# A change to a kernel

A Trainium2 kernel in Tile for eight cores. Each change is traced through the code before it is run; then its result is given, and at the end why.

## The inputs

From the reference program:

~~~python
D_MODEL = 1024
BATCH = 1
SEQ = 1024
DEPTH = 1
DIFF_HEADS = 4
DIFF_HEAD_DIM = 64
DIFF_VAL_DIM = 2 * DIFF_HEAD_DIM
RET_HEADS = 4
RET_KEY_DIM = 64
RET_VAL_DIM = 128
D_FF = 256 * ((8 * D_MODEL // 3 + 255) // 256)
CONV_WIDTH = 3
Q_BLOCK = 128
RET_CHUNK = 128
NORM_EPS = 1e-6
SUBLN_EPS = 1e-5
SPLIT_SIZES = (
    DIFF_HEADS * DIFF_HEAD_DIM,
    DIFF_HEADS * DIFF_HEAD_DIM,
    DIFF_HEADS * DIFF_HEAD_DIM,
    DIFF_HEADS * DIFF_HEAD_DIM,
    DIFF_HEADS * DIFF_VAL_DIM,
    RET_HEADS * RET_KEY_DIM,
    RET_HEADS * RET_KEY_DIM,
    RET_HEADS * RET_VAL_DIM,
    RET_HEADS * RET_VAL_DIM,
    D_MODEL,
    D_MODEL,
)
D_IN = sum(SPLIT_SIZES)
kernel_name = 'hybrid_diffattn_retention_convffn'
_drawn_inputs = setup_float32
def setup_float32(seed: int = 0) -> dict:
    key = jax.random.key(0)
    ks = jax.random.split(key, 20)
    L, D, F = DEPTH, D_MODEL, D_FF
    nrm = lambda k, shape, fan: jax.random.normal(k, shape, jnp.float32) * (fan ** -0.5)
    gain = lambda k, shape: 1.0 + 0.02 * jax.random.normal(k, shape, jnp.float32)
    return {
        'x': jax.random.normal(ks[0], (BATCH, SEQ, D), jnp.float32),
        'g_mix': gain(ks[1], (L, D)),
        'w_in': nrm(ks[2], (L, D, D_IN), D),
        'lam_q1': 0.1 * jax.random.normal(ks[3], (L, DIFF_HEAD_DIM), jnp.float32),
        'lam_k1': 0.1 * jax.random.normal(ks[4], (L, DIFF_HEAD_DIM), jnp.float32),
        'lam_q2': 0.1 * jax.random.normal(ks[5], (L, DIFF_HEAD_DIM), jnp.float32),
        'lam_k2': 0.1 * jax.random.normal(ks[6], (L, DIFF_HEAD_DIM), jnp.float32),
        'g_diff_sub': gain(ks[7], (L, DIFF_VAL_DIM)),
        'w_diff_proj': nrm(ks[8], (L, DIFF_HEADS * DIFF_VAL_DIM, D), DIFF_HEADS * DIFF_VAL_DIM),
        'w_ret_proj': nrm(ks[9], (L, RET_HEADS * RET_VAL_DIM, D), RET_HEADS * RET_VAL_DIM),
        'w_out': nrm(ks[10], (L, D, D), D),
        'g_ffn': gain(ks[11], (L, D)),
        'w_up': nrm(ks[12], (L, D, 2 * F), D),
        'conv_w': nrm(ks[13], (L, CONV_WIDTH, 2 * F), CONV_WIDTH),
        'conv_b': 0.01 * jax.random.normal(ks[14], (L, 2 * F), jnp.float32),
        'w_down': nrm(ks[15], (L, F, D), F),
        'g_final': gain(ks[16], (D,)),
    }
def setup_float32(seed=0):
    import zlib
    import numpy as np
    out = dict(_drawn_inputs(seed))
    spreads = {}
    factors = {'lam_q1': 4.679,
     'lam_k1': 3.392,
     'lam_q2': 8.0,
     'g_diff_sub': 6.256,
     'g_ffn': 4.07,
     'conv_b': 8.0,
     'g_final': 2.861}
    for name, (base, spread) in spreads.items():
        noise = np.random.default_rng([zlib.crc32(name.encode()), seed]).standard_normal(out[name].shape)
        drawn = base * np.exp(spread * noise) if base else spread * noise
        out[name] = __import__('jax').numpy.asarray(drawn.astype(out[name].dtype))
    for name, factor in factors.items():
        out[name] = (out[name] * factor).astype(out[name].dtype)
    return out
def setup_inputs():
    return {k: jnp.asarray(v).astype(jnp.bfloat16) for k, v in setup_float32(0).items()}
~~~

## The kernel

This version passes the check below. Parts that the changes do not touch are left out, as marked.

~~~python
import math
from contextlib import ExitStack
import numpy as np
from concourse import bass, mybir
from concourse.bass import Dst, Src
from concourse.bass import RemoteDMATransfer as Transfer
from concourse.libnrt import get_dma_mask_from_physical, logical_to_physical_core_id
from concourse.masks import make_identity
BF = mybir.dt.bfloat16
F32 = mybir.dt.float32
ACT = mybir.ActivationFunctionType
ALU = mybir.AluOpType
ENG = mybir.EngineType
GROUPS = [list(range(8))]
F = 2816
FH = F // 2
NF = FH // 128
LAM_INIT = 0.8 - 0.6 * math.exp(-0.3 * 0)
BIG = 1.0e30
K = 1024
SYNC = mybir.DependencyInfo(mybir.DependencyClass.Sync, mybir.DependencyReason.DATA)
def input_shard_spec():
    return {"w_down": (None, "hbm", None)}
def core_table():
    t = np.zeros((8, 8), np.float32)
    for r in range(8):
        h, p = r // 2, r % 2
        shift = 128.0 * (2 * p - 1)
        lg = math.log(1.0 - 2.0 ** (-5.0 - h))
        t[r, :5] = shift, -shift, -(2.0 ** (-8.0 * (h + 1.0) / 4)), lg, lg * shift
    return t
def phys(arm, r):
    return logical_to_physical_core_id(
        arm.logical - arm.logical % 8 + r, arm.node_id_4, trn_type="TRN2"
    )
def engines(arm, r, n=16):
    m = get_dma_mask_from_physical(arm.pa.phys, phys(arm, r))
    return sum(1 << e for e in [e for e in range(16) if m >> e & 1][:n])
def split_engines(arm, ranks, per):
    taken, out = 0, {}
    for r in sorted(ranks, key=lambda r: (bin(engines(arm, r)).count("1"), r)):
        free = engines(arm, r) & ~taken
        mine = [e for e in range(16) if free >> e & 1][:per]
        assert len(mine) == per
        out[r] = sum(1 << e for e in mine)
        taken |= out[r]
    return out
def kernel(tc, ins, outs):
    nc = tc.nc
    PE, DVE, SC, GP = nc.tensor, nc.vector, nc.scalar, nc.gpsimd
    x = ins["x"][0]
    out = outs[0][0]
    pid = nc.sync.partition_id()
# ... lines 54 to 56 left out
    with ctx:
        cons = ctx.enter_context(tc.sbuf_pool(name="cons", bufs=1))
        big = ctx.enter_context(tc.sbuf_pool(name="big", bufs=1))
        def at(shape, name, off):
            return big.tile(shape, BF, name=name, offset=off)
        wg = at([128, 8, 2, 512], "wg", 0)
        wdr = at([128, 2, 4, 512], "wdr", 16 * K)
        wo = at([128, 8, 1024], "wo", 24 * K)
        FG = [(0, 3), (3, 6), (6, 9), (9, 11)]
# ... lines 66 to 76 left out
        xT = xall[:, 4:8, :].rearrange("q a n -> q (a n)").rearrange("q (k n) -> q k n", k=8)
        fin = xall
        scal = cons.tile([128, 8], F32, name="scal")
        ident = cons.tile([128, 128], BF, name="ident")
        onesf = cons.tile([128, 128], F32, name="onesf")
        nhalf = cons.tile([128, 8], F32, name="nhalf")
        gtile = cons.tile([128, 128], BF, name="gtile")
        gT = cons.tile([128, 16], F32, name="gT")
        gfin = cons.tile([128, 1024], BF, name="gfin")
        gsub = cons.tile([128, 128], BF, name="gsub")
        lams = cons.tile([128, 4, 64], BF, name="lams")
        lamn = cons.tile([128, 1], F32, name="lamn")
        ctile = cons.tile([128, 128], BF, name="ctile")
        cT = cons.tile([128, 88], F32, name="cT")
        xm = cons.tile([128, 2, 1024], BF, name="xm")
        xTm = cons.tile([128, 8, 2, 128], BF, name="xTm")
        pk = cons.tile([128, 2048], BF, name="pk")
        par = cons.tile([128, 2048], BF, name="par")
        bias = cons.tile([128, 2, 512], F32, name="bias")
        dec = cons.tile([128, 2, 512], F32, name="dec")
        recv = cons.tile([128, 2, 4, 2, 128], BF, name="recv")
        mpar = cons.tile([128, 4, 128], BF, name="mpar")
        h2cat = cons.tile([128, 8, 260], BF, name="h2cat")
        halo = cons.tile([128, 2, 8, 2], BF, name="halo")
        zhalo = cons.tile([128, 8, 2], BF, name="zhalo")
        prt = cons.tile([128, 1024], BF, name="prt")
        x2 = cons.tile([128, 1024], F32, name="x2")
        table = nc.inline_tensor(core_table(), name="core_table")
        coll = ctx.enter_context(
            tc.collective(
                replica_groups=GROUPS,
                shared_outs=[
                    t[:] for t in (par, recv, mpar, h2cat, halo, prt, fin)
                ],
                sems=16,
# ... lines 112 to 116 left out
        att = late.enter_context(tc.sbuf_pool(name="att", bufs=1))
        ps = late.enter_context(tc.psum_pool(name="ps", bufs=2))
        S2 = lambda: ps.tile([128, 2, 512], F32, name="S2")
        A1 = lambda: ps.tile([128, 512], F32, name="a1")
        TR = lambda: ps.tile([128, 8, 128], BF, name="tr")
        TO = lambda: ps.tile([128, 512], F32, name="tr")
        def send(fn):
            for arm in tc.SwitchCoreId([ENG.Pool], n=128):
                fn(arm, arm.logical % 8)
        def to_partner(dst, src, sem):
            send(
                lambda arm, r: coll.remote_dma(
                    dst, src, remote_sem=sem, pid=phys(arm, r ^ 1) % 8,
                    routing_id=arm.pa.rid, dma_engine_mask=engines(arm, r ^ 1),
                )
            )
            coll.wait_inc(sem, 16, acquire=[dst])
        ctx.enter_context(
            tc.manual_schedule(
                engines={ENG.PE, ENG.DVE, ENG.Activation, ENG.Pool, ENG.SP}
            )
        )
        wk = ins["w_in"][0].rearrange("(k q) n -> q k n", q=128)
        recent = []
        def ld(dst, src, depth=8):
            d = nc.sync.dma_start(out=dst, in_=src)
            if len(recent) >= depth:
                tc.add_manual_dep(d.ins, recent[-depth].ins.name, SYNC, reason="pace")
            recent.append(d)
        nc.scalar.dma_start(
            out=gtile[0:8, :], in_=ins["g_mix"][0].rearrange("(k q) -> k q", q=128)
        )
        nc.scalar.dma_start(
            out=gtile[8:16, :], in_=ins["g_ffn"][0].rearrange("(k q) -> k q", q=128)
        )
        def load_x(i):
            ld(xo[i], x[bass.ds(p * 128 + i * 256, 128), :])
        def load_w(dst, base, n):
            ld(dst, wk[:, :, bass.ds(h * n + base, n)])
        load_x(0)
        ld(scal[:], table[bass.ds(pid, 1), :].to_broadcast([128, 8]))
# ... lines 158 to 164 left out
        load_w(wV[:, 0], 1024, 128)
        load_w(wkr[:, :, 0, :], 1536, 64)
        load_w(wkr[:, :, 1, :], 1792, 64)
        for j, n in enumerate(("lam_q1", "lam_k1", "lam_q2", "lam_k2")):
            ld(lams[:, j, :], ins[n][0:1, :].to_broadcast([128, 64]))
        ld(gsub[:], ins["g_diff_sub"][0:1, :].to_broadcast([128, 128]))
        load_w(wV[:, 1], 2048, 128)
        ld(xm[:, 1, :], x[bass.ds(pid * 128, 128), :])
        ld(xm[:, 0, :], x[bass.ds(h * 256 + 128 - p * 128, 128), :])
        load_w(wV[:, 2], 2560, 128)
        for g in range(2):
            for k in range(0, 8, 2):
                ld(
                    wg[:, k : k + 2, g, :],
                    wk[:, k : k + 2, bass.ds(p * 512 + 3072 + 1024 * g, 512)],
                    5,
                )
        ld(gfin[:], ins["g_final"][:].unsqueeze(0).to_broadcast([128, 1024]), 5)
        for z, n in ((1, "w_ret_proj"), (0, "w_diff_proj")):
            v = ins[n][0].rearrange("(k q) n -> q k n", q=128)
            for k in (0, 2):
                ld(wdr[:, z, k : k + 2, :], v[:, k : k + 2, bass.ds(p * 512, 512)], 5)
        for half in range(2):
            off = p * 512 if half == 0 else 512 - p * 512
            v = ins["w_out"][0][bass.ds(off, 512), :].rearrange("(k q) n -> q k n", q=128)
            for k in range(4):
                ld(wo[:, 4 * half + k, :], v[:, k, :], 5)
        for j in range(3):
            for g in range(2):
                ld(
                    ctile[22 * j + 11 * g : 22 * j + 11 * g + 11, :],
                    ins["conv_w"][0, j, bass.ds(p * FH + g * F, FH)].rearrange(
                        "(f q) -> f q", q=128
                    ),
                )
        for g in range(2):
            ld(
                ctile[66 + 11 * g : 77 + 11 * g, :],
                ins["conv_b"][0, bass.ds(p * FH + g * F, FH)].rearrange("(f q) -> f q", q=128),
            )
        wuv = ins["w_up"][0].rearrange("(k q) n -> q k n", q=128)
        for gi, (a, b) in enumerate(FG):
            for g in range(2):
                for k in range(0, 8, 4):
                    ld(
                        wup[gi][:, k : k + 4, g, :],
                        wuv[:, k : k + 4, bass.ds(p * FH + g * F + a * 128, (b - a) * 128)],
                        5,
                    )
        make_identity(nc, ident[:])
        GP.memset(nhalf[:], -0.5)
        GP.memset(onesf[:], 1.0)
        dist = att.tile([128, 2, 512], F32, name="sb", bufs=2)
        GP.iota(
            dist[:], pattern=[[0, 2], [-256, 4], [-1, 128]], base=768, channel_multiplier=1,
            allow_small_or_imprecise_dtypes=True,
# ... lines 221 to 227 left out
        gps = ps.tile([128, 128], BF, name="tr")
        PE.transpose(gps[:, 0:16], gtile[0:16, :], ident[0:16, 0:16])
        DVE.tensor_copy(gT[:], gps[:, 0:16])
        def gTb(j):
            return gT[:, j : j + 4].unsqueeze(2).to_broadcast([128, 4, 128])
        DVE.tensor_scalar(dist[:, 1, :], dist[:, 1, :], scal[:, 0:1], None, ALU.add)
        msk = att.tile([128, 2, 512], F32, name="sb", bufs=2)
        DVE.tensor_scalar(msk[:], dist[:], 0.0, -BIG, ALU.is_lt, ALU.mult)
        junk = att.tile([128, 1024], BF, name="junk")
        def rstd(dst, mean, eps, extra=None):
            ms = att.tile([128, 4], F32, name="ms", bufs=4)
            c = mean.shape[-1]
            GP.tensor_scalar(ms[:, :c], mean, 1.0, eps, ALU.mult, ALU.add)
            if extra is not None:
                GP.tensor_tensor(ms[:, :c], ms[:, :c], extra, ALU.add)
            GP.tensor_tensor(dst, ms[:, :c], nhalf[:, :c], ALU.pow)
        r4 = att.tile([128, 4], F32, name="r4")
        r4h = att.tile([128, 4], F32, name="r4h")
        ss4 = att.tile([128, 4], F32, name="ss4")
        diag = att.tile([128, 4, 128], F32, name="A", bufs=2)
        RB = att.tile([128, 512], F32, name="RB")
        kps, qps = A1(), A1()
        Rps = S2()
        wqkf = wqk[:].rearrange("q k s n -> q k (s n)")
        wkrf = wkr[:].rearrange("q k s n -> q k (s n)")
        def evac_xT(t, dst, j):
            for half in range(2):
                DVE.tensor_tensor(
                    dst(4 * half), t[:, 4 * half : 4 * half + 4, :], gTb(j + 4 * half), ALU.mult
                )
        def xpose(i):
            t = TR()
            for k in range(8):
                PE.transpose(t[:, k, :], xo[i][:, k * 128 : (k + 1) * 128], ident[:])
            SC.activation(junk[:], xo[i], ACT.Square, scale=1.0 / 32, accum_out=ss4[:, i : i + 1])
            rstd(r4[:, i : i + 1], ss4[:, i : i + 1], 1e-6)
            GP.tensor_scalar(diag[:, i, :], ident[:], r4[:, i : i + 1], None, ALU.mult)
            evac_xT(t, lambda k: xT[:, k : k + 4, i * 128 : (i + 1) * 128], 0)
        def kmm(i):
            for k in range(8):
                PE.matmul(
                    kps[:, i * 128 : (i + 1) * 128], wqkf[:, k, 128:256],
                    xT[:, k, i * 128 : (i + 1) * 128], start=(k == 0), stop=(k == 7),
                )
        def rmm(i):
            PE.matmul(
                Rps[:, 0, i * 128 : (i + 1) * 128], onesf[:], diag[:, i, :], start=True, stop=True
            )
        def rcopy(a, b):
            SC.copy(RB[:, a * 128 : b * 128], Rps[:, 0, a * 128 : b * 128])
        def kevac(a, b):
            s = slice(a * 128, b * 128)
            DVE.scalar_tensor_tensor(pk[:, s], kps[:, s], 0.125, RB[:, s], ALU.mult, ALU.mult)
# ... lines 281 to 284 left out
        kmm(1)
        rmm(0)
        xpose(3)
        kmm(2)
        rmm(1)
        kmm(3)
        rmm(2)
        rcopy(0, 3)
        qT = att.tile([128, 512], BF, name="qT")
        qrT = att.tile([64, 512], BF, name="qrT")
        for k in range(4):
            PE.matmul(qps[:], wqkf[:, k, 0:128], xT[:, k, :], start=(k == 0), stop=False)
        rmm(3)
        rcopy(3, 4)
        kevac(0, 3)
        kevac(3, 4)
        to_partner(par[:, 0:512], pk[:, 0:512], s_k)
        for k in range(4, 8):
            PE.matmul(qps[:], wqkf[:, k, 0:128], xT[:, k, :], start=False, stop=(k == 7))
        DVE.tensor_tensor(qT[:], qps[:], RB[:], ALU.mult)
        DVE.tensor_scalar(r4h[:], r4[:], 0.5, None, ALU.mult)
        DVE.scalar_tensor_tensor(bias[:], dist[:], scal[:, 2:3], msk[:], ALU.mult, ALU.add)
        def rows(ps_t, s, blocks):
            for i in blocks:
                for k in range(8):
                    PE.matmul(
                        ps_t[:, i * 128 : (i + 1) * 128], xT[:, k, i * 128 : (i + 1) * 128],
                        wV[:, s, k, :], start=(k == 0), stop=(k == 7),
                    )
        def row_evac(dst, ps_t, r):
            DVE.tensor_tensor(
                dst.rearrange("q (i n) -> q i n", i=4),
                ps_t[:].rearrange("q (i n) -> q i n", i=4),
                r[:].unsqueeze(2).to_broadcast([128, 4, 128]),
                ALU.mult,
            )
        kv = (pk, par)
        VA, KR, VR = 512, 1024, 1536
        sp, nmx, P, sums, rc, ncf, Am, oT = {}, {}, {}, {}, {}, {}, {}, {}
        def s_mm(i, s):
            n = (i + 1) * 128
            sp[i, s] = S2()
            for c in range(2):
                PE.matmul(
                    sp[i, s][:, c, 0:n], qT[64 * s : 64 * s + 64, i * 128 : (i + 1) * 128],
                    kv[c][64 * s : 64 * s + 64, 0:n], start=True, stop=True,
                )
        def s_max(i, s):
            n = (i + 1) * 128
            sb = att.tile([128, 2, 512], F32, name="sb", bufs=2)
            nmx = att.tile([128, 1], F32, name="nmx", bufs=4)
            DVE.tensor_tensor_reduce(
                out=sb[:, :, 0:n], in0=sp[i, s][:, :, 0:n], in1=bias[:, :, 512 - n : 512],
                scale=-1.0, scalar=3.0e38, op0=ALU.add, op1=ALU.min, accum_out=nmx[:],
            )
            if s == 0:
                sums[i] = att.tile([128, 2], F32, name="sums", bufs=3)
            P[i, s] = att.tile([128, 2, 512], BF, name=f"P{s}", bufs=2)
            SC.activation(
                P[i, s][:, :, 0:n], sb[:, :, 0:n], ACT.Exp, bias=nmx[:], scale=-1.0,
                accum_out=sums[i][:, s : s + 1],
            )
        def s_mix(i):
            n = (i + 1) * 128
            rc[i] = att.tile([128, 2], F32, name="rc", bufs=3)
            ncf = att.tile([128, 1], F32, name="ncf", bufs=2)
            DVE.reciprocal(rc[i][:], sums[i][:])
            DVE.tensor_scalar(ncf[:], sums[i][:, 0:1], lamn[:], rc[i][:, 1:2], ALU.mult, ALU.mult)
            Am[i] = att.tile([128, 2, 512], BF, name="A", bufs=2)
            DVE.scalar_tensor_tensor(
                Am[i][:, :, 0:n], P[i, 1][:, :, 0:n], ncf[:], P[i, 0][:, :, 0:n],
                ALU.mult, ALU.add,
            )
        def a_v(i):
            m = 2 * (i + 1)
            t = TR()
            aT = att.tile([128, 8, 128], BF, name="aT", bufs=2)
            for mm in range(m):
                c, j = divmod(mm, i + 1)
                PE.transpose(t[:, mm, :], Am[i][:, c, j * 128 : (j + 1) * 128], ident[:])
            SC.copy(aT[:, 0:m, :], t[:, 0:m, :])
            o = TO()
            for mm in range(m):
                c, j = divmod(mm, i + 1)
                PE.matmul(
                    o[:, 0:128], aT[:, mm, :], kv[c][:, VA + j * 128 : VA + (j + 1) * 128],
                    start=(mm == 0), stop=(mm == m - 1),
                )
            oT[i] = o
        def a_norm(i):
            o = oT[i]
            sq = att.tile([128, 1], F32, name="dsq", bufs=2)
            rn = att.tile([128, 1], F32, name="drn", bufs=2)
            an = att.tile([128, 128], BF, name="an", bufs=2)
            SC.activation(
                junk[:, 0:128], o[:, 0:128], ACT.Square, scale=rc[i][:, 0:1], accum_out=sq[:]
            )
            ms = att.tile([128, 4], F32, name="ms", bufs=4)
            GP.tensor_scalar(ms[:, 0:1], sq[:], 1.0 / 128, 1e-5, ALU.mult, ALU.add)
            GP.tensor_tensor(rn[:], ms[:, 0:1], nhalf[:, 0:1], ALU.pow)
            GP.tensor_scalar(rn[:], rn[:], rc[i][:, 0:1], 1.0 - LAM_INIT, ALU.mult, ALU.mult)
            DVE.scalar_tensor_tensor(an[:], o[:, 0:128], rn[:], gsub[:], ALU.mult, ALU.mult)
            t = TR()
            PE.transpose(t[:, 0, :], an[:], ident[:])
            ant = att.tile([128, 128], BF, name="ant", bufs=2)
            SC.copy(ant[:], t[:, 0, :])
            def go(arm, r):
                hh, pp = r // 2, r % 2
                coll.remote_dma_fused(
                    [
                        Transfer(
                            dma_engine_mask=engines(arm, 2 * i, 8),
                            srcs=[Src(ant[:])],
                            dsts=[
                                Dst(
                                    recv[:, 0, hh, slot, :], rid=arm.pa.rid,
                                    pnc=phys(arm, q) % 8, write_sem=s_a.sem,
                                )
                                for slot, q in ((1, 2 * i + pp), (0, 2 * i + 1 - pp))
                            ],
                        )
                    ]
                )
            send(go)
        rp = att.tile([128, 4, 2, 512], BF, name="scr")
        def r_scores(j):
            w = (4 - j) * 128
            t = S2()
            for c in range(2):
                PE.matmul(
                    t[:, c, 0:w], kv[c][0:64, KR + j * 128 : KR + (j + 1) * 128],
                    qrT[:, j * 128 : 512], start=True, stop=True,
                )
            DVE.tensor_tensor(rp[:, j, :, 0:w], t[:, :, 0:w], dec[:, :, 0:w], ALU.mult)
        sg = att.tile([128, 512], BF, name="sg")
        def r_out():
            o = A1()
            for i in range(4):
                m = 0
                for j in range(i + 1):
                    for c in range(2):
                        PE.matmul(
                            o[:, i * 128 : (i + 1) * 128],
                            rp[:, j, c, (i - j) * 128 : (i - j + 1) * 128],
                            kv[c][:, VR + j * 128 : VR + (j + 1) * 128],
                            start=(m == 0), stop=(m == 2 * i + 1),
                        )
                        m += 1
            sq = att.tile([128, 4], F32, name="rsq")
            rn = att.tile([128, 4], F32, name="rrn")
            for i in range(4):
                SC.activation(
                    junk[:, 0:128], o[:, i * 128 : (i + 1) * 128], ACT.Square,
                    scale=128.0 ** -0.5, accum_out=sq[:, i : i + 1],
                )
            rstd(rn[:], sq[:], 1e-5)
            return o, rn
        def r_send(o, rn):
            rr = att.tile([128, 4, 128], BF, name="rr")
            t = TR()
            for i in range(4):
                DVE.scalar_tensor_tensor(
                    rr[:, i, :], o[:, i * 128 : (i + 1) * 128], rn[:, i : i + 1],
                    sg[:, i * 128 : (i + 1) * 128], ALU.mult, ALU.mult,
                )
                PE.transpose(t[:, i, :], rr[:, i, :], ident[:])
            rt = att.tile([128, 4, 128], BF, name="rt")
            SC.copy(rt[:], t[:, 0:4, :])
            def go(arm, r):
                hh, pp = r // 2, r % 2
                masks = split_engines(arm, [2 * i for i in range(4)], 4)
                coll.remote_dma_fused(
                    [
                        Transfer(
                            dma_engine_mask=masks[2 * i],
                            srcs=[Src(rt[:, i, :])],
                            dsts=[
                                Dst(
                                    recv[:, 1, hh, slot, :], rid=arm.pa.rid,
                                    pnc=phys(arm, q) % 8, write_sem=s_r.sem,
                                )
                                for slot, q in ((1, 2 * i + pp), (0, 2 * i + 1 - pp))
                            ],
                        )
                        for i in range(4)
                    ]
                )
            send(go)
        rm = att.tile([128, 2], F32, name="rm")
        def mid_stats():
            ss = att.tile([128, 2], F32, name="ssm")
            for s in range(2):
                SC.activation(
                    junk[:], xm[:, s, :], ACT.Square, scale=1.0 / 32, accum_out=ss[:, s : s + 1]
                )
            rstd(rm[:], ss[:], 1e-6)
        def mid_xT(s):
            xn = att.tile([128, 1024], BF, name="xn", bufs=2)
            DVE.tensor_scalar(xn[:], xm[:, s, :], rm[:, s : s + 1], None, ALU.mult)
            t = TR()
            for k in range(8):
                PE.transpose(t[:, k, :], xn[:, k * 128 : (k + 1) * 128], ident[:])
            evac_xT(t, lambda k: xTm[:, k : k + 4, s, :], 0)
        def gates(g, c0):
            y = A1()
            for c in (c0, c0 + 1):
                for k in range(8):
                    PE.matmul(
                        y[:, (c - c0) * 256 : (c - c0 + 1) * 256],
                        wg[:, k, g, c * 128 : (c + 1) * 128],
                        xTm[:, k].rearrange("q s n -> q (s n)"),
                        start=(k == 0), stop=(k == 7),
                    )
            SC.activation(
                tg[:, g, c0 : c0 + 2, :], y[:].rearrange("q (c n) -> q c n", c=2), ACT.Tanh,
                scale=0.5,
            )
        vaps = A1()
        rows(vaps, 0, (0, 1))
        s_mm(3, 0)
        s_mm(3, 1)
        s_max(3, 0)
        s_max(3, 1)
        rows(vaps, 0, (2, 3))
        row_evac(pk[:, VA : VA + 512], vaps, r4)
        to_partner(par[:, VA : VA + 512], pk[:, VA : VA + 512], s_va)
        lj = att.tile([128, 64], F32, name="lj")
        ls = att.tile([128, 2], F32, name="ls")
        le = att.tile([128, 2], F32, name="le")
        for j in range(2):
            DVE.tensor_tensor_reduce(
                out=lj[:], in0=lams[:, 2 * j, :], in1=lams[:, 2 * j + 1, :],
                scale=1.0, scalar=0.0, op0=ALU.mult, op1=ALU.add, accum_out=ls[:, j : j + 1],
            )
        SC.activation(le[:], ls[:], ACT.Exp)
        DVE.scalar_tensor_tensor(
            lamn[:], le[:, 1:2], -LAM_INIT, le[:, 0:1], ALU.add, ALU.subtract
        )
        krps = A1()
        for k in range(8):
            PE.matmul(krps[:], wkrf[:, k, :], xT[:, k, :], start=(k == 0), stop=(k == 7))
        DVE.scalar_tensor_tensor(
            pk[0:64, KR : KR + 512], krps[64:128, :], 0.125, RB[64:128, :], ALU.mult, ALU.mult
        )
        s_mm(2, 0)
        s_mm(2, 1)
        s_max(2, 0)
        s_mix(3)
        vrps = A1()
        rows(vrps, 1, range(4))
        DVE.tensor_tensor(qrT[:], krps[0:64, :], RB[0:64, :], ALU.mult)
        s_max(2, 1)
        row_evac(pk[:, VR : VR + 512], vrps, r4)
        to_partner(par[:, KR:2048], pk[:, KR:2048], s_rv)
        a_v(3)
        de = att.tile([128, 2, 512], F32, name="sb", bufs=2)
        SC.activation(de[:, 0, :], dec[:, 0, :], ACT.Exp, scale=scal[:, 3:4])
        SC.activation(de[:, 1, :], dec[:, 1, :], ACT.Exp, scale=scal[:, 3:4], bias=scal[:, 4:5])
        DVE.scalar_tensor_tensor(
            dec[:, 0, :], dec[:, 0, :], 0.0, de[:, 0, :], ALU.is_ge, ALU.mult
        )
        DVE.scalar_tensor_tensor(
            dec[:, 1, :], dec[:, 1, :], scal[:, 1:2], de[:, 1, :], ALU.is_ge, ALU.mult
        )
        grps = A1()
        rows(grps, 2, range(4))
        s_mix(2)
        mid_stats()
        a_norm(3)
        s_mm(1, 0)
        s_mm(1, 1)
        s_max(1, 0)
        s_max(1, 1)
        grn = att.tile([128, 512], BF, name="grn")
        grt = att.tile([128, 512], BF, name="grt")
        row_evac(grn[:], grps, r4h)
        SC.activation(grt[:], grn[:], ACT.Tanh)
        DVE.scalar_tensor_tensor(sg[:], grt[:], 1.0, grn[:], ALU.add, ALU.mult)
        a_v(2)
        r_scores(0)
        r_scores(1)
        a_norm(2)
        s_mix(1)
        r_scores(2)
        r_scores(3)
        s_mm(0, 0)
        s_mm(0, 1)
        s_max(0, 0)
        s_max(0, 1)
        a_v(1)
        o, rn = r_out()
        s_mix(0)
        a_norm(1)
        a_v(0)
        r_send(o, rn)
        a_norm(0)
        mid_xT(0)
        mid_xT(1)
        tg = att.tile([128, 2, 4, 256], BF, name="scr")
        gates(1, 0)
        gates(1, 2)
        gates(0, 0)
        gates(0, 2)
        coll.wait_inc(s_r, 32, acquire=[recv[:, 1]])
        coll.wait_inc(s_a, 64, acquire=[recv[:, 0]])
        cps = ps.tile([128, 128], BF, name="tr")
        PE.transpose(cps[:, 0:88], ctile[0:88, :], ident[0:88, 0:88])
        DVE.tensor_copy(cT[:], cps[:, 0:88])
        def proj(z, c, y):
            for hh in range(4):
                PE.matmul(
                    y[:, c, :], wdr[:, z, hh, c * 128 : (c + 1) * 128],
                    recv[:, z, hh].rearrange("q s n -> q (s n)"),
                    start=(hh == 0), stop=(hh == 3),
                )
        def Y():
            return S2()[:].rearrange("q a n -> q (a n)").rearrange("q (c n) -> q c n", c=4)
        mr = att.tile([128, 4, 256], BF, name="P0", bufs=2)
# ... lines 603 to 606 left out
        mall = att.tile([128, 2, 4, 128], BF, name="P1", bufs=2)
        ya = Y()
        for c in range(4):
            proj(0, c, ya)
            ma = att.tile([128, 256], BF, name="ma", bufs=2)
# ... lines 612 to 618 left out
        for half in range(2):
# ... lines 620 to 627 left out
        xs = att.tile([128, 2], F32, name="xs")
        r2 = att.tile([128, 1], F32, name="r2")
        h2n = att.tile([128, 1024], BF, name="xn", bufs=2)
# ... lines 631 to 644 left out
        for half in (1, 0):
# ... lines 646 to 649 left out
        h2e = att.tile([128, 8, 2], BF, name="h2e")
# ... lines 651 to 688 left out
        send(send_h2)
        coll.wait_inc(s_h2, 16, acquire=[h2cat[:, :, 2:130]])
        coll.wait_inc(s_halo, 16, acquire=[halo[:]])
        late.close()
        ff = ctx.enter_context(tc.sbuf_pool(name="ff", bufs=2, reuse_waits="tile"))
        fp = ctx.enter_context(tc.psum_pool(name="fp", bufs=2, reuse_waits="tile"))
        wdn = [
            at([128, NF, 512], "wdn0", o_early),
            at([128, NF, 512], "wdn1", 0),
        ]
        wdv = ins["w_down"][0].rearrange("(f q) n -> q f n", q=128)
        for n in range(2):
            for a, b in FG:
                ld(wdn[n][:, a:b, :], wdv[:, a:b, n * 512 : (n + 1) * 512], 5)
        def cw(j, g, f):
            c = j * 22 + g * 11 + f
            return cT[:, c : c + 1]
        act = ff.tile([128, NF, 2, 128], BF, name="act", bufs=1)
        us, zs = {}, {}
        def up(f, lo, hi):
            gi = [i for i, (a, e) in enumerate(FG) if a <= f < e][0]
            fo = f - FG[gi][0]
            for g in range(2):
                if (f, g) not in us:
                    us[f, g] = fp.tile([128, 2, 130], F32, name="u", bufs=4)
                u = us[f, g][:].rearrange("q s n -> q (s n)")
                for k in range(8):
                    PE.matmul(
                        u[:, lo:hi], wup[gi][:, k, g, fo * 128 : (fo + 1) * 128],
                        h2cat[:, k, lo:hi], start=(k == 0), stop=(k == 7),
                    )
        def conv(f):
            for g in range(2):
                u = us[f, g]
                t1 = ff.tile([128, 2, 128], F32, name=f"t1{g}")
                t2 = ff.tile([128, 2, 128], F32, name=f"t2{g}")
                z = zs[f, g] = ff.tile([128, 2, 128], F32, name=f"z{g}")
# ... lines 726 to 734 left out
        def gate(f):
            sl = ff.tile([128, 2, 128], F32, name="sl")
            SC.activation(sl[:], zs[f, 0][:], ACT.Silu)
            GP.tensor_tensor(act[:, f], sl[:], zs[f, 1][:], ALU.mult)
# ... lines 739 to 751 left out
        dpar = fp.tile([128, 2, 512], F32, name="d")
# ... lines 753 to 758 left out
        po = ff.tile([128, 1024], BF, name="po", bufs=1)
# ... lines 760 to 762 left out
        down = fp.tile([128, 2, 512], F32, name="d")
        y = ff.tile([128, 1024], F32, name="y", bufs=1)
        yg = ff.tile([128, 1024], F32, name="yg", bufs=1)
        yo = ff.tile([128, 1024], BF, name="yo", bufs=1)
        yj = ff.tile([128, 512], BF, name="yj", bufs=1)
        ys = ff.tile([128, 4], F32, name="ys", bufs=1)
        yt = ff.tile([128, 4], F32, name="yt", bufs=1)
        xr = ff.tile([128, 1024], F32, name="xr", bufs=1)
        CH = [(0, 512), (512, 768), (768, 1024)]
# ... lines 772 to 809 left out
~~~

## The check

Each version is built for the chip and then run in the instruction-level simulator with its race detector on. The run must end, and the outputs must be finite and agree with the reference within bounds. A version can fail by a data race, a semaphore race, a deadlock, NaN or inf, wrong values, a read of memory that it has not written, or a refusal by the build. The simulator fills memory that was never written with NaN and refuses most reads of bytes that still belong to an earlier tile. Tile gives a tile its slot at its first write; tiles of one tag take their slots in the order in which the code first writes them, while other ready work may be reordered; a deadlock over slots is found when the kernel is built.

## Change 1, to the kernel above

~~~diff
--- before.py
+++ after.py
@@ -101,6 +101,7 @@
         zhalo = cons.tile([128, 8, 2], BF, name="zhalo")
         prt = cons.tile([128, 1024], BF, name="prt")
         x2 = cons.tile([128, 1024], F32, name="x2")
+        gmix = h2cat[:].rearrange("q k n -> q (k n)")[:, 0:1024]
         table = nc.inline_tensor(core_table(), name="core_table")
         coll = ctx.enter_context(
             tc.collective(
@@ -138,11 +139,15 @@
         )
         wk = ins["w_in"][0].rearrange("(k q) n -> q k n", q=128)
         recent = []
-        def ld(dst, src, depth=8):
+        later = []
+        def ld(dst, src, depth=4):
             d = nc.sync.dma_start(out=dst, in_=src)
             if len(recent) >= depth:
                 tc.add_manual_dep(d.ins, recent[-depth].ins.name, SYNC, reason="pace")
             recent.append(d)
+            if later:
+                sd, ss = later.pop(0)
+                nc.sync.dma_start(out=sd, in_=ss)
         nc.scalar.dma_start(
             out=gtile[0:8, :], in_=ins["g_mix"][0].rearrange("(k q) -> k q", q=128)
         )
@@ -154,7 +159,7 @@
         def load_w(dst, base, n):
             ld(dst, wk[:, :, bass.ds(h * n + base, n)])
         load_x(0)
-        ld(scal[:], table[bass.ds(pid, 1), :].to_broadcast([128, 8]))
+        nc.sync.dma_start(out=scal[:], in_=table[bass.ds(pid, 1), :].to_broadcast([128, 8]))
         load_w(wqk[:, :, 2, :], 512, 64)
         load_w(wqk[:, :, 3, :], 768, 64)
         load_x(1)
@@ -162,46 +167,46 @@
         load_x(3)
         load_w(wqk[:, :, 0, :], 0, 64)
         load_w(wqk[:, :, 1, :], 256, 64)
+        for j, n in enumerate(("lam_q1", "lam_k1", "lam_q2", "lam_k2")):
+            later.append((lams[:, j, :], ins[n][0:1, :].to_broadcast([128, 64])))
+        later.append((gsub[:], ins["g_diff_sub"][0:1, :].to_broadcast([128, 128])))
+        for j in range(3):
+            for g in range(2):
+                later.append((
+                    ctile[22 * j + 11 * g : 22 * j + 11 * g + 11, :],
+                    ins["conv_w"][0, j, bass.ds(p * FH + g * F, FH)].rearrange(
+                        "(f q) -> f q", q=128
+                    ),
+                ))
+        for g in range(2):
+            later.append((
+                ctile[66 + 11 * g : 77 + 11 * g, :],
+                ins["conv_b"][0, bass.ds(p * FH + g * F, FH)].rearrange("(f q) -> f q", q=128),
+            ))
         load_w(wV[:, 0], 1024, 128)
         load_w(wkr[:, :, 0, :], 1536, 64)
         load_w(wkr[:, :, 1, :], 1792, 64)
-        for j, n in enumerate(("lam_q1", "lam_k1", "lam_q2", "lam_k2")):
-            ld(lams[:, j, :], ins[n][0:1, :].to_broadcast([128, 64]))
-        ld(gsub[:], ins["g_diff_sub"][0:1, :].to_broadcast([128, 128]))
+        ld(xm[:, 1, :], x[bass.ds(pid * 128, 128), :])
+        ld(gmix[:], ins["g_mix"][0:1, :].to_broadcast([128, 1024]))
+        ld(xm[:, 0, :], x[bass.ds(h * 256 + 128 - p * 128, 128), :])
         load_w(wV[:, 1], 2048, 128)
-        ld(xm[:, 1, :], x[bass.ds(pid * 128, 128), :])
-        ld(xm[:, 0, :], x[bass.ds(h * 256 + 128 - p * 128, 128), :])
         load_w(wV[:, 2], 2560, 128)
-        for g in range(2):
+        for g in (1, 0):
             for k in range(0, 8, 2):
                 ld(
                     wg[:, k : k + 2, g, :],
                     wk[:, k : k + 2, bass.ds(p * 512 + 3072 + 1024 * g, 512)],
-                    5,
-                )
-        ld(gfin[:], ins["g_final"][:].unsqueeze(0).to_broadcast([128, 1024]), 5)
+                )
         for z, n in ((1, "w_ret_proj"), (0, "w_diff_proj")):
             v = ins[n][0].rearrange("(k q) n -> q k n", q=128)
             for k in (0, 2):
-                ld(wdr[:, z, k : k + 2, :], v[:, k : k + 2, bass.ds(p * 512, 512)], 5)
+                ld(wdr[:, z, k : k + 2, :], v[:, k : k + 2, bass.ds(p * 512, 512)])
+        ld(gfin[:], ins["g_final"][:].unsqueeze(0).to_broadcast([128, 1024]))
         for half in range(2):
             off = p * 512 if half == 0 else 512 - p * 512
             v = ins["w_out"][0][bass.ds(off, 512), :].rearrange("(k q) n -> q k n", q=128)
             for k in range(4):
-                ld(wo[:, 4 * half + k, :], v[:, k, :], 5)
-        for j in range(3):
-            for g in range(2):
-                ld(
-                    ctile[22 * j + 11 * g : 22 * j + 11 * g + 11, :],
-                    ins["conv_w"][0, j, bass.ds(p * FH + g * F, FH)].rearrange(
-                        "(f q) -> f q", q=128
-                    ),
-                )
-        for g in range(2):
-            ld(
-                ctile[66 + 11 * g : 77 + 11 * g, :],
-                ins["conv_b"][0, bass.ds(p * FH + g * F, FH)].rearrange("(f q) -> f q", q=128),
-            )
+                ld(wo[:, 4 * half + k, :], v[:, k, :])
         wuv = ins["w_up"][0].rearrange("(k q) n -> q k n", q=128)
         for gi, (a, b) in enumerate(FG):
             for g in range(2):
@@ -209,7 +214,6 @@
                     ld(
                         wup[gi][:, k : k + 4, g, :],
                         wuv[:, k : k + 4, bass.ds(p * FH + g * F + a * 128, (b - a) * 128)],
-                        5,
                     )
         make_identity(nc, ident[:])
         GP.memset(nhalf[:], -0.5)
@@ -287,20 +291,16 @@
         xpose(3)
         kmm(2)
         rmm(1)
+        rmm(2)
+        rmm(3)
+        rcopy(0, 4)
         kmm(3)
-        rmm(2)
-        rcopy(0, 3)
         qT = att.tile([128, 512], BF, name="qT")
         qrT = att.tile([64, 512], BF, name="qrT")
-        for k in range(4):
-            PE.matmul(qps[:], wqkf[:, k, 0:128], xT[:, k, :], start=(k == 0), stop=False)
-        rmm(3)
-        rcopy(3, 4)
-        kevac(0, 3)
-        kevac(3, 4)
+        kevac(0, 4)
         to_partner(par[:, 0:512], pk[:, 0:512], s_k)
-        for k in range(4, 8):
-            PE.matmul(qps[:], wqkf[:, k, 0:128], xT[:, k, :], start=False, stop=(k == 7))
+        for k in range(8):
+            PE.matmul(qps[:], wqkf[:, k, 0:128], xT[:, k, :], start=(k == 0), stop=(k == 7))
         DVE.tensor_tensor(qT[:], qps[:], RB[:], ALU.mult)
         DVE.tensor_scalar(r4h[:], r4[:], 0.5, None, ALU.mult)
         DVE.scalar_tensor_tensor(bias[:], dist[:], scal[:, 2:3], msk[:], ALU.mult, ALU.add)
@@ -312,15 +312,12 @@
                         wV[:, s, k, :], start=(k == 0), stop=(k == 7),
                     )
         def row_evac(dst, ps_t, r):
-            DVE.tensor_tensor(
-                dst.rearrange("q (i n) -> q i n", i=4),
-                ps_t[:].rearrange("q (i n) -> q i n", i=4),
-                r[:].unsqueeze(2).to_broadcast([128, 4, 128]),
-                ALU.mult,
-            )
+            for i in range(4):
+                sl = slice(i * 128, (i + 1) * 128)
+                SC.activation(dst[:, sl], ps_t[:, sl], ACT.Copy, scale=r[:, i : i + 1])
         kv = (pk, par)
         VA, KR, VR = 512, 1024, 1536
-        sp, nmx, P, sums, rc, ncf, Am, oT = {}, {}, {}, {}, {}, {}, {}, {}
+        sp, P, sums, es, Am, aTs, oT, ans = {}, {}, {}, {}, {}, {}, {}, {}
         def s_mm(i, s):
             n = (i + 1) * 128
             sp[i, s] = S2()
@@ -337,6 +334,10 @@
                 out=sb[:, :, 0:n], in0=sp[i, s][:, :, 0:n], in1=bias[:, :, 512 - n : 512],
                 scale=-1.0, scalar=3.0e38, op0=ALU.add, op1=ALU.min, accum_out=nmx[:],
             )
+            sp[i, s] = sb, nmx
+        def s_exp(i, s):
+            n = (i + 1) * 128
+            sb, nmx = sp[i, s]
             if s == 0:
                 sums[i] = att.tile([128, 2], F32, name="sums", bufs=3)
             P[i, s] = att.tile([128, 2, 512], BF, name=f"P{s}", bufs=2)
@@ -346,44 +347,48 @@
             )
         def s_mix(i):
             n = (i + 1) * 128
-            rc[i] = att.tile([128, 2], F32, name="rc", bufs=3)
+            rc = att.tile([128, 1], F32, name="rc", bufs=2)
             ncf = att.tile([128, 1], F32, name="ncf", bufs=2)
-            DVE.reciprocal(rc[i][:], sums[i][:])
-            DVE.tensor_scalar(ncf[:], sums[i][:, 0:1], lamn[:], rc[i][:, 1:2], ALU.mult, ALU.mult)
+            es[i] = att.tile([128, 1], F32, name="es", bufs=3)
+            DVE.reciprocal(rc[:], sums[i][:, 1:2])
+            DVE.tensor_scalar(ncf[:], sums[i][:, 0:1], lamn[:], rc[:], ALU.mult, ALU.mult)
+            DVE.tensor_scalar(
+                es[i][:], sums[i][:, 0:1], sums[i][:, 0:1], 1e-5, ALU.mult, ALU.mult
+            )
             Am[i] = att.tile([128, 2, 512], BF, name="A", bufs=2)
-            DVE.scalar_tensor_tensor(
-                Am[i][:, :, 0:n], P[i, 1][:, :, 0:n], ncf[:], P[i, 0][:, :, 0:n],
-                ALU.mult, ALU.add,
-            )
-        def a_v(i):
+            p2 = P[i, 1][:, :, 0:n]
+            DVE.tensor_scalar(p2, p2, ncf[:], None, ALU.mult)
+            DVE.tensor_tensor(Am[i][:, :, 0:n], p2, P[i, 0][:, :, 0:n], ALU.add)
+        def a_t(i):
             m = 2 * (i + 1)
             t = TR()
-            aT = att.tile([128, 8, 128], BF, name="aT", bufs=2)
+            aTs[i] = aT = att.tile([128, 8, 128], BF, name="aT", bufs=2)
             for mm in range(m):
                 c, j = divmod(mm, i + 1)
                 PE.transpose(t[:, mm, :], Am[i][:, c, j * 128 : (j + 1) * 128], ident[:])
             SC.copy(aT[:, 0:m, :], t[:, 0:m, :])
-            o = TO()
+        def a_v(i):
+            m = 2 * (i + 1)
+            oT[i] = o = TO()
             for mm in range(m):
                 c, j = divmod(mm, i + 1)
                 PE.matmul(
-                    o[:, 0:128], aT[:, mm, :], kv[c][:, VA + j * 128 : VA + (j + 1) * 128],
+                    o[:, 0:128], aTs[i][:, mm, :], kv[c][:, VA + j * 128 : VA + (j + 1) * 128],
                     start=(mm == 0), stop=(mm == m - 1),
                 )
-            oT[i] = o
-        def a_norm(i):
-            o = oT[i]
             sq = att.tile([128, 1], F32, name="dsq", bufs=2)
             rn = att.tile([128, 1], F32, name="drn", bufs=2)
+            ans[i] = rn
+            SC.activation(
+                junk[:, 0:128], o[:, 0:128], ACT.Square, scale=128.0 ** -0.5, accum_out=sq[:]
+            )
+            GP.tensor_tensor(rn[:], sq[:], es[i][:], ALU.add)
+            GP.tensor_tensor(rn[:], rn[:], nhalf[:, 0:1], ALU.pow)
+        def a_norm(i):
             an = att.tile([128, 128], BF, name="an", bufs=2)
-            SC.activation(
-                junk[:, 0:128], o[:, 0:128], ACT.Square, scale=rc[i][:, 0:1], accum_out=sq[:]
-            )
-            ms = att.tile([128, 4], F32, name="ms", bufs=4)
-            GP.tensor_scalar(ms[:, 0:1], sq[:], 1.0 / 128, 1e-5, ALU.mult, ALU.add)
-            GP.tensor_tensor(rn[:], ms[:, 0:1], nhalf[:, 0:1], ALU.pow)
-            GP.tensor_scalar(rn[:], rn[:], rc[i][:, 0:1], 1.0 - LAM_INIT, ALU.mult, ALU.mult)
-            DVE.scalar_tensor_tensor(an[:], o[:, 0:128], rn[:], gsub[:], ALU.mult, ALU.mult)
+            DVE.scalar_tensor_tensor(
+                an[:], oT[i][:, 0:128], ans[i][:], gsub[:], ALU.mult, ALU.mult
+            )
             t = TR()
             PE.transpose(t[:, 0, :], an[:], ident[:])
             ant = att.tile([128, 128], BF, name="ant", bufs=2)
@@ -407,15 +412,18 @@
                 )
             send(go)
         rp = att.tile([128, 4, 2, 512], BF, name="scr")
-        def r_scores(j):
+        rsp = {}
+        def r_mm(j):
             w = (4 - j) * 128
-            t = S2()
+            rsp[j] = t = S2()
             for c in range(2):
                 PE.matmul(
                     t[:, c, 0:w], kv[c][0:64, KR + j * 128 : KR + (j + 1) * 128],
                     qrT[:, j * 128 : 512], start=True, stop=True,
                 )
-            DVE.tensor_tensor(rp[:, j, :, 0:w], t[:, :, 0:w], dec[:, :, 0:w], ALU.mult)
+        def r_mul(j):
+            w = (4 - j) * 128
+            DVE.tensor_tensor(rp[:, j, :, 0:w], rsp[j][:, :, 0:w], dec[:, :, 0:w], ALU.mult)
         sg = att.tile([128, 512], BF, name="sg")
         def r_out():
             o = A1()
@@ -471,41 +479,58 @@
                 )
             send(go)
         rm = att.tile([128, 2], F32, name="rm")
-        def mid_stats():
-            ss = att.tile([128, 2], F32, name="ssm")
-            for s in range(2):
-                SC.activation(
-                    junk[:], xm[:, s, :], ACT.Square, scale=1.0 / 32, accum_out=ss[:, s : s + 1]
-                )
-            rstd(rm[:], ss[:], 1e-6)
-        def mid_xT(s):
-            xn = att.tile([128, 1024], BF, name="xn", bufs=2)
-            DVE.tensor_scalar(xn[:], xm[:, s, :], rm[:, s : s + 1], None, ALU.mult)
+        ssm = att.tile([128, 2], F32, name="ssm")
+        xg = [att.tile([128, 1024], BF, name="xn", bufs=2) for _ in range(2)]
+        def mid_sq(s):
+            SC.activation(
+                junk[:], xm[:, s, :], ACT.Square, scale=1.0 / 32, accum_out=ssm[:, s : s + 1]
+            )
+        def mid_t(s):
             t = TR()
             for k in range(8):
-                PE.transpose(t[:, k, :], xn[:, k * 128 : (k + 1) * 128], ident[:])
-            evac_xT(t, lambda k: xTm[:, k : k + 4, s, :], 0)
-        def gates(g, c0):
-            y = A1()
-            for c in (c0, c0 + 1):
-                for k in range(8):
-                    PE.matmul(
-                        y[:, (c - c0) * 256 : (c - c0 + 1) * 256],
-                        wg[:, k, g, c * 128 : (c + 1) * 128],
-                        xTm[:, k].rearrange("q s n -> q (s n)"),
-                        start=(k == 0), stop=(k == 7),
-                    )
-            SC.activation(
-                tg[:, g, c0 : c0 + 2, :], y[:].rearrange("q (c n) -> q c n", c=2), ACT.Tanh,
-                scale=0.5,
-            )
+                PE.transpose(t[:, k, :], xg[s][:, k * 128 : (k + 1) * 128], ident[:])
+            SC.copy(xTm[:, :, s, :], t[:])
+        gy = {}
+        def gate_mm(g, c):
+            if c % 2 == 0:
+                gy[g] = A1()
+            for k in range(8):
+                PE.matmul(
+                    gy[g][:, (c % 2) * 256 : (c % 2) * 256 + 256],
+                    wg[:, k, g, c * 128 : (c + 1) * 128],
+                    xTm[:, k].rearrange("q s n -> q (s n)"),
+                    start=(k == 0), stop=(k == 7),
+                )
+            if c % 2:
+                SC.activation(
+                    tg[:, g, c - 1 : c + 1, :], gy[g][:].rearrange("q (c n) -> q c n", c=2),
+                    ACT.Tanh, scale=0.5,
+                )
+        mid_sq(1)
+        mid_sq(0)
+        for s in (1, 0):
+            GP.tensor_tensor(xg[s][:], xm[:, s, :], gmix[:], ALU.mult)
+        rstd(rm[:], ssm[:], 1e-6)
+        de = att.tile([128, 2, 512], F32, name="sb", bufs=2)
+        SC.activation(de[:, 0, :], dec[:, 0, :], ACT.Exp, scale=scal[:, 3:4])
+        SC.activation(de[:, 1, :], dec[:, 1, :], ACT.Exp, scale=scal[:, 3:4], bias=scal[:, 4:5])
+        for c in range(2):
+            DVE.scalar_tensor_tensor(
+                dec[:, c, :], dec[:, c, :], scal[:, 1:2] if c else 0.0, de[:, c, :],
+                ALU.is_ge, ALU.mult,
+            )
+        DVE.tensor_scalar(gsub[:], gsub[:], 1.0 - LAM_INIT, None, ALU.mult)
         vaps = A1()
         rows(vaps, 0, (0, 1))
         s_mm(3, 0)
         s_mm(3, 1)
+        rows(vaps, 0, (2, 3))
         s_max(3, 0)
         s_max(3, 1)
-        rows(vaps, 0, (2, 3))
+        s_exp(3, 0)
+        s_exp(3, 1)
+        s_mm(2, 0)
+        s_mm(2, 1)
         row_evac(pk[:, VA : VA + 512], vaps, r4)
         to_partner(par[:, VA : VA + 512], pk[:, VA : VA + 512], s_va)
         lj = att.tile([128, 64], F32, name="lj")
@@ -517,74 +542,84 @@
                 scale=1.0, scalar=0.0, op0=ALU.mult, op1=ALU.add, accum_out=ls[:, j : j + 1],
             )
         SC.activation(le[:], ls[:], ACT.Exp)
+        s_max(2, 0)
+        s_exp(2, 0)
         DVE.scalar_tensor_tensor(
             lamn[:], le[:, 1:2], -LAM_INIT, le[:, 0:1], ALU.add, ALU.subtract
         )
+        s_mix(3)
         krps = A1()
         for k in range(8):
             PE.matmul(krps[:], wkrf[:, k, :], xT[:, k, :], start=(k == 0), stop=(k == 7))
+        a_t(3)
+        s_max(2, 1)
+        s_exp(2, 1)
         DVE.scalar_tensor_tensor(
             pk[0:64, KR : KR + 512], krps[64:128, :], 0.125, RB[64:128, :], ALU.mult, ALU.mult
         )
-        s_mm(2, 0)
-        s_mm(2, 1)
-        s_max(2, 0)
-        s_mix(3)
+        DVE.tensor_tensor(qrT[:], krps[0:64, :], RB[0:64, :], ALU.mult)
         vrps = A1()
         rows(vrps, 1, range(4))
-        DVE.tensor_tensor(qrT[:], krps[0:64, :], RB[0:64, :], ALU.mult)
-        s_max(2, 1)
+        a_v(3)
         row_evac(pk[:, VR : VR + 512], vrps, r4)
         to_partner(par[:, KR:2048], pk[:, KR:2048], s_rv)
-        a_v(3)
-        de = att.tile([128, 2, 512], F32, name="sb", bufs=2)
-        SC.activation(de[:, 0, :], dec[:, 0, :], ACT.Exp, scale=scal[:, 3:4])
-        SC.activation(de[:, 1, :], dec[:, 1, :], ACT.Exp, scale=scal[:, 3:4], bias=scal[:, 4:5])
-        DVE.scalar_tensor_tensor(
-            dec[:, 0, :], dec[:, 0, :], 0.0, de[:, 0, :], ALU.is_ge, ALU.mult
-        )
-        DVE.scalar_tensor_tensor(
-            dec[:, 1, :], dec[:, 1, :], scal[:, 1:2], de[:, 1, :], ALU.is_ge, ALU.mult
-        )
-        grps = A1()
-        rows(grps, 2, range(4))
-        s_mix(2)
-        mid_stats()
-        a_norm(3)
         s_mm(1, 0)
         s_mm(1, 1)
+        grps = A1()
+        rows(grps, 2, (0, 1))
+        for s in (1, 0):
+            DVE.tensor_scalar(xg[s][:], xg[s][:], rm[:, s : s + 1], None, ALU.mult)
+        s_mix(2)
         s_max(1, 0)
+        a_norm(3)
+        s_exp(1, 0)
+        a_t(2)
         s_max(1, 1)
+        s_exp(1, 1)
+        rows(grps, 2, (2, 3))
+        a_v(2)
+        s_mm(0, 0)
+        s_mm(0, 1)
         grn = att.tile([128, 512], BF, name="grn")
         grt = att.tile([128, 512], BF, name="grt")
-        row_evac(grn[:], grps, r4h)
+        DVE.tensor_tensor(
+            grn[:].rearrange("q (i n) -> q i n", i=4), grps[:].rearrange("q (i n) -> q i n", i=4),
+            r4h[:].unsqueeze(2).to_broadcast([128, 4, 128]), ALU.mult,
+        )
+        s_max(0, 0)
+        s_exp(0, 0)
+        s_max(0, 1)
+        s_exp(0, 1)
         SC.activation(grt[:], grn[:], ACT.Tanh)
-        DVE.scalar_tensor_tensor(sg[:], grt[:], 1.0, grn[:], ALU.add, ALU.mult)
-        a_v(2)
-        r_scores(0)
-        r_scores(1)
+        r_mm(0)
+        r_mm(1)
         a_norm(2)
         s_mix(1)
-        r_scores(2)
-        r_scores(3)
-        s_mm(0, 0)
-        s_mm(0, 1)
-        s_max(0, 0)
-        s_max(0, 1)
+        r_mul(0)
+        mid_t(1)
+        a_t(1)
+        r_mul(1)
+        r_mm(2)
+        r_mm(3)
+        s_mix(0)
         a_v(1)
+        mid_t(0)
+        a_t(0)
+        r_mul(2)
+        r_mul(3)
+        DVE.scalar_tensor_tensor(sg[:], grt[:], 1.0, grn[:], ALU.add, ALU.mult)
+        a_v(0)
         o, rn = r_out()
-        s_mix(0)
         a_norm(1)
-        a_v(0)
+        a_norm(0)
+        tg = att.tile([128, 2, 4, 256], BF, name="tg")
+        gate_mm(1, 0)
+        gate_mm(1, 1)
         r_send(o, rn)
-        a_norm(0)
-        mid_xT(0)
-        mid_xT(1)
-        tg = att.tile([128, 2, 4, 256], BF, name="scr")
-        gates(1, 0)
-        gates(1, 2)
-        gates(0, 0)
-        gates(0, 2)
+        gate_mm(1, 2)
+        gate_mm(1, 3)
+        for c in range(4):
+            gate_mm(0, c)
         coll.wait_inc(s_r, 32, acquire=[recv[:, 1]])
         coll.wait_inc(s_a, 64, acquire=[recv[:, 0]])
         cps = ps.tile([128, 128], BF, name="tr")
@@ -699,7 +734,7 @@
         wdv = ins["w_down"][0].rearrange("(f q) n -> q f n", q=128)
         for n in range(2):
             for a, b in FG:
-                ld(wdn[n][:, a:b, :], wdv[:, a:b, n * 512 : (n + 1) * 512], 5)
+                ld(wdn[n][:, a:b, :], wdv[:, a:b, n * 512 : (n + 1) * 512])
         def cw(j, g, f):
             c = j * 22 + g * 11 + f
             return cT[:, c : c + 1]
~~~

### Trace

1. The diff, in order:
   - `gmix`: a view of the first 1024 columns of `h2cat`, a shared output.
   - `ld`: depth 4, with a `later` list of unpaced small loads (`lams`, `gsub`, `ctile`). `scal` loads directly. The loads are reordered and `gmix` is added.
   - Projections: `rmm`/`rcopy(0, 4)`, `kmm(3)`, one `kevac(0, 4)`, `qps` in one loop.
   - `row_evac` moves to ScalarE. `s_max` splits into `s_max` and `s_exp`. `s_mix` gains `es`, and `rc` becomes [128,1].
   - `a_v` splits into `a_t` and `a_v`; `a_norm` is shortened.
   - `r_scores` splits into `r_mm` and `r_mul`. The mid norm goes through `xg` (tag `xn`), gates become `gate_mm`, and `tg` gets its own tag.
   - The main sequence is reordered (tags `sb`, `P0`, `P1`, `A`, `aT`, `S2`, `a1`, `tr`).

2. Loads. `later` holds 4+1+6+2 = 13 pairs, one popped per `ld`. After the appends come wV0, two wkr, xm1, gmix, xm0, wV1, wV2, then eight `wg`: 16 calls. The list is empty before `wdr`, and every small load is traced before `DVE.tensor_scalar(gsub[:], ...)`, the `lams` reduces and the `ctile` transpose. Those readers therefore depend on the DMAs. Each `ld` depends on the fourth one back in the same list, which is always earlier, so no cycle.

3. `gmix`. Row size of `h2cat` is 8*260 = 2080 elements, so 0:1024 is in bounds. It is written by `ld(gmix[:], ...)` and read by `GP.tensor_tensor(xg[s][:], xm[:, s, :], gmix[:], ALU.mult)`. Can a peer's h2 write land before that read? `coll.wait_inc(s_a, 64, ...)` counts 8 senders times 8 engines, so a peer needs this core's own `a_norm` sends. Before `an` for block 3, DVE multiplies `xg` by `rm`, which needs the GP products. The send carries `ant`, which needs `an`. The read thus precedes this core's send, and hence a peer's h2 send if that follows the printed wait (`send_h2` is partly left out, but its data derive from `recv`). Closed by the 64 count.

4. `S2`, two slots: Rps, (3,0), (3,1), (2,0), (2,1), (1,0), (1,1), (0,0), (0,1), r0..r3, then `Y`. `s_mm(2,*)` follows both `s_max(3,*)`. `s_mm(1,*)` follows `s_max(2,1)`. `s_mm(0,*)` follows `s_max(1,1)`. `r_mm(0)`, `r_mm(1)` follow `s_max(0,*)`. `r_mm(2)`, `r_mm(3)` follow `r_mul(0)`, `r_mul(1)`. Each third tile finds its predecessor's reader already traced.

5. `a1`, two slots: kps, qps, vaps, krps, vrps, grps, o, then gate tiles. krps is read by KR and `qrT` before grps. vrps is evacuated before `o`. grps is read into `grn` before `gate_mm(1, 0)`. The second gate tile, at `gate_mm(1, 2)`, needs the slot of `o`, read last in `r_send` just above it, or that of the first gate tile, read last by the Tanh of `gate_mm(1, 1)`. Both readers are traced before it.

6. `tr`, two slots, with each `oT[i]` live until `an`. Order: a_t3, o3, n3, a_t2, o2, n2, mid1, a_t1, o1, mid0, a_t0, o0, n1, n0. Could a_t0 stall on o1 for ever? With strict rotation a_t0 needs o1 freed by `an` of block 1. DVE reaches that after `s_mix(0)`, `r_mul(2)`, `r_mul(3)` and `sg`, whose PE inputs are before a_t0. Its `rn` needs only a Square and GP work from `a_v(1)`. PE therefore waits and resumes. If slots go to any free one, mid0's slot serves. Then n1 takes a freed slot after `an`, and n0 likewise. No cycle either way.

7. SBUF rings. `sb`: dist, msk, de, then one per score. `s_max(2,0)` reuses the slot of (3,0), read by `s_exp(3,0)`; the rest keep that distance. `P0`/`P1`: P for block 1 needs `s_mix(3)`, for block 0 `s_mix(2)`, both earlier. `sums` and `es`, three deep: block 0 needs block 3, whose readers are `s_mix(3)` and `a_v(3)`. `A`: diag, then 3, 2, 1, 0; block 1 needs `a_t(3)`. `aT`: block 1 needs `a_v(3)`. `drn`: block 1 needs `a_norm(3)`, block 0 `a_norm(2)`. All earlier.

8. Exchange. `a_v(3)` now precedes the `s_rv` exchange. It reads only the VA columns, whose `to_partner(..., s_va)` is above. If Pool blocks at the `s_va` wait, the partner's VA send needs nothing from this core's later sends. The `r_mm` reads of KR follow `s_rv`. No cross-core cycle.

9. PSUM. `rcopy(0, 4)` follows all four `rmm`; `kevac(0, 4)` follows `kmm(3)`. ScalarE `row_evac` follows all eight-step groups of its bank. Groups in one bank run one after another, so a `start` clearing the bank's bits touches no open group; the Trainium skill's PSUM page says the data stay. `ACT.Copy` with `scale=r[:, i : i + 1]` is a [128,1] operand, and the ScalarE page allows scale as a per-partition pointer. GP touches no PSUM: it takes `sq`, `es`, `xg`, `gmix`, all SBUF.

10. Values. Old factor: rc0 · (mean(o²)·rc0² + 1e-5)^-0.5 · 0.8. New: (mean(o²) + 1e-5·s0²)^-0.5, with `gsub` scaled by 0.8 once, the same algebra. `scale=128.0 ** -0.5` gives the mean under Square. `xTm` was x·rm transposed then times g; now g multiplies before the transpose, using a full-row broadcast. `ncf` still equals s0·lamn/s1, with `lamn` written before `s_mix(3)`. Extra bf16 roundings are small. The masked `dec` is the same expression moved up, after `bias` has been formed.

11. Space. `tg` as its own tag adds 2*4*256*2 = 4096 bytes; small tags change by tens. `cons` sums to about 44,704 bytes. The offsets and shapes of `wup`, `xall` and the early weights are left out, so the total cannot be formed. Guessing them as disjoint, about 112 KiB, would put the sum near or over the ≈208 KiB that the SBUF page gives, but any overlap among them removes that. Left as a risk, not a finding.

12. Weighing. No printed line yields a race, slot cycle, stale read or changed value. The riskiest new access is `gmix` inside `h2cat`, closed by `coll.wait_inc(s_a, 64, ...)`. The remaining doubt is the 4 KiB of `tg`, which would be a build refusal. The forecast is a pass.

Verdict before the run: it passes the check (chance of passing: 66 in 100).

### Result

The version was refused by the build.

~~~text
ValueError: Not enough space for pool "att" with 54.3125 kb per partition, max_allocated=0 in MemoryType.SB. There was 52.1875 kb per partition left
Pool allocated at kernel.py:145
~~~

## Trying a fix

The message says that pool "att" asks for 54.3125 kb per partition where 52.1875 kb is left: 2.125 kb too much. Step 11 left this open. The line that tips it is `tg = att.tile([128, 2, 4, 256], BF, name="tg")`: 2·4·256·2 = 4096 bytes under a tag of its own, while `rp` keeps 4·2·512·2 = 8192 bytes under "scr". Before the change `tg` lay in that slot. A repair must free at least 2.125 kb without tying live tiles together. Tag "scr" suits: the last reads of `rp` are the matmuls of `r_out()`, traced before `gate_mm(1, 0)`, and the first write of `tg` is the Tanh after `gate_mm(1, 1)`. Shrinking a ring would instead remove buffering from the reordered sequence.

~~~diff
--- before.py
+++ after.py
@@ -613,5 +613,5 @@
         a_norm(1)
         a_norm(0)
-        tg = att.tile([128, 2, 4, 256], BF, name="tg")
+        tg = att.tile([128, 2, 4, 256], BF, name="scr")
         gate_mm(1, 0)
         gate_mm(1, 1)
~~~

The pool falls to 50.3125 kb, 1.875 kb under what is left. The Tanh waits for the matmuls of `r_out()`, which stand earlier on TensorE and need nothing from `tg`, so no cycle arises. The refusal came before scheduling, so a slot or race fault in the reordered sequence, chiefly in the "tr" ring or `gmix` inside `h2cat`, could still show. The recount of both finds none, so a pass is likely. Chance of passing: 86 in 100.

The patched version passed the check.

The run confirms that 50.3125 kb fits and that the reordered sequence and `gmix` pass with the detector on; the patched version was not run on a chip. The patch cures the fault for the check. It gives up the separate slot of `tg`. The rest of the change stands, and no other printed place needs mending.

## Why change 1 failed

The deciding rule comes from the builder: tiles of one tag share slots sized to the largest of them, and a pool must fit in what the other pools leave. Before the change, `tg` and `rp` shared tag `scr`, and the pool needed 51,456 bytes, 1984 below the limit of 53,440. With slots padded to 32 bytes, `es` adds 96 and the shorter ring of `rc` removes 32, which the spare room covers; `tg` alone goes beyond it.

On a chip. The build refuses this version, so no program exists and nothing reaches a chip.

The trace in hindsight. Step 11 reached the place and left it: "Left as a risk, not a finding." It counted the 4096 bytes of `tg` but said "the total cannot be formed" and gave no sum for `att`, whose printed tiles, padded to 32 bytes, give 55,616 bytes.

With that sum its own figures turn "near or over" into over: 44,704 for `cons`, its guess of 112 KiB (114,688) for the weights and 55,616 make 215,008 bytes, against 212,992 for 208 KiB. That is 2016 over, close to the 2176 reported. The step set the danger aside with "any overlap among them removes that", although no printed line lays one of the early weights over another: the later `wdn1`, at offset 0, reuses the place of `wg`, and the value of `o_early`, where `wdn0` lies, is in a left-out line. Step 12 then ranked the risk below a pass.

Step 8 also leaves open that Pool blocks at the `s_va` wait, which does not happen; its conclusion stands without that case. By default `coll.wait_inc` executes nothing and holds no engine; later accesses of the `acquire=` buffer wait.

To carry over. When a change adds a tag, takes a tile out of a shared tag, enlarges a tag's largest tile or raises its `bufs`, in a pool whose tiles have no `offset=`, add up every tag of that pool at its largest tile times `bufs`, with padding, and set it against what the other pools leave.
